# A change to a kernel

A Trainium2 kernel in Tile for eight cores. Each change is traced through the code before it is run; then its result is given, and at the end why.

## The inputs

From the reference program:

~~~python
D_MODEL = 1024
BATCH = 1
SEQ = 512
DEPTH = 1
D_MIX = D_MODEL
C_CONV = D_MIX // 4
C_POOL = D_MIX // 4
C_ATTN = D_MIX - C_CONV - C_POOL
DIFF_HEADS = 4
DIFF_HEAD_DIM = C_ATTN // (2 * DIFF_HEADS)
CONV_WIDTH = 31
POOL_WINDOWS = (2, 4, 8, 16)
POOL_GROUP = C_POOL // len(POOL_WINDOWS)
N_IN = 2 * C_CONV + C_POOL + 3 * C_ATTN
N_EXPERT_GROUPS = 4
EXPERTS_PER_GROUP = 4
N_EXPERTS = N_EXPERT_GROUPS * EXPERTS_PER_GROUP
D_EXPERT = D_MODEL // 4
MOE_TOP_K = 2
ATTN_BLOCK = 128
NORM_EPS = 1e-6
kernel_name = "hymba_conv_pool_diffattn_hmoe"
_drawn_inputs = setup_float32
def setup_float32(seed: int = 0) -> dict:
    key = jax.random.key(0)
    ks = iter(jax.random.split(key, 40))
    L = DEPTH
    def nrm(shape, scale):
        return jax.random.normal(next(ks), shape, jnp.float32) * scale
    def gain(shape):
        return 1.0 + nrm(shape, 0.02)
    return {
        "x": nrm((BATCH, SEQ, D_MODEL), 1.0),
        "attn_norm_g": gain((L, D_MODEL)),
        "w_in": nrm((L, D_MODEL, N_IN), D_MODEL ** -0.5),
        "conv_w": nrm((L, CONV_WIDTH, C_CONV), CONV_WIDTH ** -0.5),
        "conv_b": nrm((L, C_CONV), 0.02),
        "conv_ln_g": gain((L, C_CONV)),
        "conv_ln_b": nrm((L, C_CONV), 0.02),
        "conv_pw_w": nrm((L, C_CONV, C_CONV), C_CONV ** -0.5),
        "conv_pw_b": nrm((L, C_CONV), 0.02),
        "pool_w": nrm((L, len(POOL_WINDOWS), POOL_GROUP, POOL_GROUP), POOL_GROUP ** -0.5),
        "pool_scale": gain((L, C_POOL)),
        "q_norm_g": gain((L, DIFF_HEAD_DIM)),
        "k_norm_g": gain((L, DIFF_HEAD_DIM)),
        "lambda_q1": nrm((L, DIFF_HEAD_DIM), 0.1),
        "lambda_k1": nrm((L, DIFF_HEAD_DIM), 0.1),
        "lambda_q2": nrm((L, DIFF_HEAD_DIM), 0.1),
        "lambda_k2": nrm((L, DIFF_HEAD_DIM), 0.1),
        "attn_sub_norm_g": gain((L, 2 * DIFF_HEAD_DIM)),
        "w_out": nrm((L, D_MIX, D_MODEL), D_MIX ** -0.5),
        "ffn_norm_g": gain((L, D_MODEL)),
        "router_g_w": nrm((L, D_MODEL, N_EXPERT_GROUPS), D_MODEL ** -0.5),
        "router_g_b": nrm((L, N_EXPERT_GROUPS), 0.01),
        "router_e_w": nrm((L, D_MODEL, N_EXPERTS), D_MODEL ** -0.5),
        "router_e_b": nrm((L, N_EXPERTS), 0.01),
        "w_gate": nrm((L, N_EXPERTS, D_MODEL, D_EXPERT), D_MODEL ** -0.5),
        "w_up": nrm((L, N_EXPERTS, D_MODEL, D_EXPERT), D_MODEL ** -0.5),
        "w_down": nrm((L, N_EXPERTS, D_EXPERT, D_MODEL), D_EXPERT ** -0.5),
    }
def setup_float32(seed=0):
    import zlib
    import numpy as np
    out = dict(_drawn_inputs(seed))
    spreads = {}
    factors = {'conv_b': 4.198,
     'conv_ln_g': 26.146,
     'conv_ln_b': 25.375,
     'conv_pw_b': 18.929,
     'pool_scale': 21.121,
     'q_norm_g': 5.093,
     'k_norm_g': 4.612,
     'lambda_k1': 2.715,
     'attn_sub_norm_g': 17.171,
     'router_g_b': 64.0,
     'router_e_b': 54.403,
     'ffn_norm_g': 7.729}
    for name, (base, spread) in spreads.items():
        noise = np.random.default_rng([zlib.crc32(name.encode()), seed]).standard_normal(out[name].shape)
        drawn = base * np.exp(spread * noise) if base else spread * noise
        out[name] = __import__('jax').numpy.asarray(drawn.astype(out[name].dtype))
    for name, factor in factors.items():
        out[name] = (out[name] * factor).astype(out[name].dtype)
    return out
def setup_inputs():
    return {k: jnp.asarray(v).astype(jnp.bfloat16) for k, v in setup_float32(0).items()}
~~~

## The kernel

This version passes the check below. Parts that the changes do not touch are left out, as marked.

~~~python
import numpy as np
import ml_dtypes
import concourse.bass as bass
from concourse import mybir
BF = mybir.dt.bfloat16
F32 = mybir.dt.float32
FR = mybir.dt.float32r
AF = mybir.ActivationFunctionType
ALU = mybir.AluOpType
AX = mybir.AxisListType
ET = mybir.EngineType
EPS = 1e-6
NEG = -1.0e30
MESH = ("core_a", "core_b", "hbm")
def input_shard_spec():
    return {
        "w_gate": (None, MESH, None, None),
        "w_up": (None, MESH, None, None),
        "w_down": (None, MESH, None, None),
    }
def _core_constants():
    c = np.zeros((8, 128, 132), np.float32)
# ... lines 23 to 41 left out
def _sum_selectors():
    s = np.zeros((128, 8, 128), np.float32)
    for R in range(8):
        for i in range(16):
            for j in range(4):
                for h in range(2):
                    s[R * 16 + i, j * 2 + h, h * 64 + 16 * j + i] = 1.0
    return s.astype(ml_dtypes.bfloat16)
def kernel(tc, ins, outs):
# ... lines 51 to 56 left out
    GROUPS = [list(range(8))]
# ... lines 58 to 61 left out
    ):
        def psum(tag, bufs, dtype=F32, shape=None):
            return pp.tile(shape or [128, 512], dtype, name=tag, tag=tag, bufs=bufs)
        def split(name, shape, src, eng=None):
            hi = sb.tile(shape, BF, name=name + "_h")
            lo = sb.tile(shape, BF, name=name + "_l")
            nc.scalar.copy(hi[:], src)
            (eng or nc.vector).tensor_tensor(lo[:], src, hi[:], ALU.subtract)
            return hi, lo
        early = tc.sbuf_pool(name="ea", bufs=1)
        ea = early.__enter__()
        x_sb = [ea.tile([128, 1024], BF, name=f"x{i}") for i in range(4)]
        wqkv = ea.tile([128, 8, 256], BF, name="wqkv")
        wcp = sb.tile([128, 8, 768], BF, name="wcp")
        x_own = sb.tile([128, 1024], BF, name="x_own")
        ident = sb.tile([128, 128], BF, name="ident")
        identf = sb.tile([128, 128], F32, name="identf")
        cst = sb.tile([128, 132], F32, name="cst")
        va = sb.tile([128, 128], BF, name="va")
        vb = sb.tile([128, 128], BF, name="vb")
        vec = sb.tile([128, 128], BF, name="vec")
        sgate = sb.tile([16, 256], BF, name="sgate")
        sel = sb.tile([128, 8, 128], BF, name="sel")
        w_out = sb.tile([128, 8, 1024], BF, name="w_out")
        w_pw = sb.tile([128, 2, 256], BF, name="w_pw")
        w_pool = sb.tile([128, 2, 128], BF, name="w_pool")
        wr = sb.tile([128, 8, 20], BF, name="wr")
        rb = sb.tile([64, 20], BF, name="rb")
        wg = [sb.tile([128, 8, 256], BF, name=f"wg{e}") for e in range(2)]
        wu = [sb.tile([128, 8, 256], BF, name=f"wu{e}") for e in range(2)]
        e1_out = sb.tile([128, 8, 64], F32, name="e1_out")
        hfa = [sb.tile([128, 8, 4, 64], BF, name=f"hfa{i}") for i in range(2)]
        gat = sb.tile([16, 8, 64], BF, name="gat")
        rs = [sb.tile([128, 4, 256], BF, name=f"rs{c}") for c in range(4)]
        fin = [sb.tile([128, 8, 128], BF, name=f"fin{c}") for c in range(4)]
# ... lines 97 to 118 left out
        for n, nm in enumerate(("lambda_q1", "lambda_k1", "lambda_q2", "lambda_k2")):
# ... lines 120 to 125 left out
        for at, nm in ((78, "conv_b"), (80, "conv_ln_g"), (82, "conv_ln_b"), (84, "conv_pw_b"), (86, "pool_scale")):
# ... lines 127 to 143 left out
        tabs = ea.tile([128, 512], F32, name="tabs")
        epst = sb.tile([128, 1], F32, name="epst")
        ones_bf = sb.tile([128, 128], BF, name="ones_bf")
        ones_f = sb.tile([128, 128], F32, name="ones_f")
        eps64 = sb.tile([128, 2, 128], BF, name="eps64")
        epsf = sb.tile([128, 128], F32, name="epsf")
        blkr = sb.tile([128, 128], FR, name="blkr")
        identr = sb.tile([128, 128], FR, name="identr")
        blk = sb.tile([128, 128], F32, name="blk")
        shift = sb.tile([128, 128], BF, name="shift")
        xT = sb.tile([128, 8, 544], BF, name="xT")
        gA = sb.tile([128, 8], F32, name="gA")
        gB = sb.tile([128, 16], F32, name="gB")
        vecT = sb.tile([128, 128], F32, name="vecT")
        wh = ea.tile([128, 8, 256], BF, name="wh")
        wl = ea.tile([128, 8, 256], BF, name="wl")
        wf = ea.tile([128, 8, 128], F32, name="wf")
        st = sb.tile([128, 5, 4], F32, name="st")
        d1 = ea.tile([128, 544], F32, name="d1")
        dg = ea.tile([128, 512], BF, name="dg")
        eps2 = sb.tile([128, 1], F32, name="eps2")
        v_sb = ea.tile([128, 4, 128], FR, name="v_sb")
        qh = ea.tile([128, 512], BF, name="qh")
        ql = ea.tile([128, 512], BF, name="ql")
        kh = ea.tile([128, 2, 2, 256], BF, name="kh")
        o_sb = sb.tile([128, 512], F32, name="o_sb")
        hw = ea.tile([128, 8, 96], F32, name="hw")
        rown = sb.tile([128, 96], F32, name="rown")
        cw = sb.tile([128, 62], BF, name="cw")
        diag = [sb.tile([128, 31, 128], BF, name=f"diag{h}") for h in range(2)]
        p0 = ea.tile([128, 2, 96], F32, name="p0")
        sA = ea.tile([128, 2, 96], F32, name="sA")
        sB = ea.tile([128, 2, 96], F32, name="sB")
        sC = ea.tile([128, 2, 96], F32, name="sC")
        sD = ea.tile([128, 2, 96], F32, name="sD")
        dsum = sb.tile([128, 2, 64], F32, name="dsum")
        hTo = [sb.tile([128, 8, 96], BF, name=f"hTo{q}") for q in range(2)]
        cen = sb.tile([128, 256], F32, name="cen")
        yb, xc, ec, mixP, mixC = (sb.tile([128, 2, 64], F32, name=n) for n in ("yb", "xc", "ec", "mixP", "mixC"))
        xq = sb.tile([128, 2, 64], BF, name="xq")
        rl = sb.tile([128, 64], F32, name="rl")
        oa = sb.tile([128, 4, 64], F32, name="oa")
        oq = sb.tile([128, 4, 64], BF, name="oq")
        ol = sb.tile([128, 256], F32, name="ol")
        mixA = sb.tile([128, 4, 64], F32, name="mixA")
        mixA2 = [sb.tile([128, 4, 64], BF, name=f"mixA{q}") for q in range(2)]
        mixP2 = [sb.tile([128, 2, 64], BF, name=f"mixP{q}") for q in range(2)]
        mixC2 = [sb.tile([128, 2, 64], BF, name=f"mixC{q}") for q in range(2)]
        sc = [sb.tile([128, 2, 64], BF, name=f"sc{q}") for q in range(2)]
        dpl = [sb.tile([128, 2, 64], BF, name=f"dpl{q}") for q in range(2)]
        gpid = nc.gpsimd.partition_id()
        tpid = nc.tensor.partition_id()
        with tc.collective(
            replica_groups=GROUPS,
            shared_outs=[e1_out[:], hfa[0][:], hfa[1][:], gat[:]] + [r[:] for r in rs] + [f[:] for f in fin],
            sems=12,
        ) as cc:
            sm = cc.sems
            def send(at, dst, src, **pat):
                inc = cc.remote_dma_broadcast_einops(dst, src, remote_sem=sm[at], **pat)
                cc.wait_inc(sm[at], inc, acquire=[dst])
            qk = [None, None]
            zv = psum("acc", 1)
            oT = None
            def cols(t, n, w):
                return t.rearrange("p (k o) -> p k o", o=1).to_broadcast([128, n, w])
            trs = {}
            def xpose(i):
                trs[i] = psum("tr", 2, BF, [128, 8, 128])
                for k in range(8):
                    nc.tensor.transpose(trs[i][:, k, :], x_sb[i][:, 128 * k:128 * k + 128], ident[:])
            def xevac(i):
                nc.vector.tensor_copy(xT[:, :, 32 + 128 * i:160 + 128 * i], trs[i][:])
            gram = {}
            def fill(n):
                f = psum("ms", 2)
                for _ in range(n):
                    nc.tensor.matmul(f[:, 0:128], lhsT=warm[:, 0:128], rhs=warm[:, 0:128], start=True, stop=True)
            def rowsum_mm(i):
                if i == 0:
                    gram[0] = psum("mm", 3)
                xs = slice(32 + 128 * i, 160 + 128 * i)
                for k in range(8):
                    nc.tensor.matmul(gram[0][:, 128 * i:128 * i + 128], lhsT=xT[:, k, xs], rhs=xT[:, k, xs], start=(i == 0 and k == 0), stop=(k == 7), skip_group_check=True)
            def rowsum(i):
                nc.vector.tensor_tensor_reduce(dg[:, 128 * i:128 * i + 128], gram[0][:, 128 * i:128 * i + 128], ident[:], 1.0, 1024.0 * EPS, ALU.mult, ALU.add, st[:, 0, i:i + 1])
            def qkproj(h, ks=range(8)):
                if 0 in ks:
                    qk[h] = psum("mm", 3)
                for k in ks:
                    for q, w in enumerate((wh, wl)):
                        nc.tensor.matmul(qk[h][:, 0:256], lhsT=w[:, k, 0:128], rhs=xT[:, k, 32 + 256 * h:288 + 256 * h], start=(k == 0 and q == 0), stop=(k == 7 and q == 1))
            def vproj(q, i):
                for k in range(8):
                    nc.tensor.matmul(zv[:, 128 * i:128 * i + 128], lhsT=xT[:, k, 32 + 128 * i:160 + 128 * i], rhs=(wh, wl)[q][:, k, 128:256], start=(q == 0 and i == 0 and k == 0), stop=(q == 1 and k == 7), skip_group_check=True)
            def vout(i):
                nc.vector.tensor_scalar(v_sb[:, i, :], zv[:, 128 * i:128 * i + 128], st[:, 2, i:i + 1], None, op0=ALU.mult)
            nrm = {}
            def qknorm_a(h):
                sq = wk.tile([128, 256], FR, name="sq")
                nc.scalar.activation(sq[:], qk[h][:, 0:256], AF.Square)
                ssm = psum("ms", 2)
                nc.tensor.matmul(ssm[:, 0:256], lhsT=blkr[:], rhs=sq[:], start=True, stop=False)
                for q in range(2):
                    nc.tensor.matmul(ssm[:, 0:256], lhsT=eps64[:, q, :], rhs=dg[:, 256 * h:256 * h + 256], start=False, stop=(q == 1))
                rr = wk.tile([128, 256], F32, name="rr")
                nc.scalar.activation(rr[:], ssm[:, 0:256], AF.Ln, bias=eps2[:], scale=1.0 / 64)
                nc.scalar.activation(rr[:], rr[:], AF.Exp, scale=-0.5)
                nrm[h] = rr
            def qknorm_b(h):
                hs = slice(256 * h, 256 * h + 256)
                qn = wk.tile([128, 256], F32, name="qn")
                nc.vector.scalar_tensor_tensor(qn[:], qk[h][:, 0:256], gB[:, 8:9], nrm[h][:], ALU.mult, ALU.mult)
                nc.scalar.copy(qh[:, hs], qn[:])
                nc.vector.tensor_tensor(ql[:, hs], qn[:], qh[:, hs], ALU.subtract)
            def qknorm_c(h):
                hs = slice(256 * h, 256 * h + 256)
                ksp = psum("ms", 2)
                nc.tensor.matmul(ksp[:, 0:256], lhsT=shift[:], rhs=qh[:, hs], start=True, stop=True)
                nc.tensor.matmul(ksp[:, 256:512], lhsT=shift[:], rhs=ql[:, hs], start=True, stop=True, skip_group_check=True)
                nc.scalar.copy(kh[:, :, h, :], ksp[:].rearrange("p (q t) -> p q t", q=2))
            def vrstd():
                nc.scalar.activation(st[:, 2, :], st[:, 0, :], AF.Ln, scale=1.0 / 1024)
                nc.scalar.activation(st[:, 2, :], st[:, 2, :], AF.Exp, scale=-0.5)
            def diag_rows():
                for i in range(4):
                    nc.gpsimd.tensor_scalar(d1[:, 32 + 128 * i:160 + 128 * i], identf[:], st[:, 0, i:i + 1], None, op0=ALU.mult)
            att = {}
            def att_s(i):
                n = 128 * (i + 1)
                S = psum("mm", 3)
                khf = kh[:].rearrange("p q h t -> p q (h t)")
                qs = slice(128 * i, 128 * i + 128)
                nc.tensor.matmul(S[:, 0:n], lhsT=qh[:, qs], rhs=khf[:, 0, 0:n], start=True, stop=False)
                nc.tensor.matmul(S[:, 0:n], lhsT=qh[:, qs], rhs=khf[:, 1, 0:n], start=False, stop=False)
                nc.tensor.matmul(S[:, 0:n], lhsT=ql[:, qs], rhs=khf[:, 0, 0:n], start=False, stop=True)
                ss = wk.tile([128, 512], F32, name="ss")
                mx = wk.tile([128, 4], F32, name="mx", bufs=4)
                nc.vector.tensor_tensor_reduce(ss[:, 0:n], S[:, 0:n], tabs[:, 512 - n:512], 1.0, 3.0e38, ALU.add, ALU.min, mx[:, 0:1])
                P = wk.tile([128, 512], FR, name="P")
                nc.scalar.activation(P[:, 0:n], ss[:, 0:n], AF.Exp, bias=mx[:, 0:1], scale=-1.0, accum_out=mx[:, 1:2])
                att[i] = (P, mx)
            def att_t(i):
                P, mx = att[i]
                tp = psum("tr", 2, F32, [128, 4, 128])
                for b in range(i + 1):
                    nc.tensor.matmul(tp[:, b, :], lhsT=P[:, 128 * b:128 * b + 128], rhs=identr[:], start=True, stop=True, skip_group_check=True)
                pT = wk.tile([128, 4, 128], FR, name="pT")
                nc.vector.reciprocal(mx[:, 2:3], mx[:, 1:2])
                D = wk.tile([128, 128], F32, name="D")
                nc.vector.tensor_scalar(D[:], identf[:], mx[:, 2:3], coef[:], op0=ALU.mult, op1=ALU.mult)
                if i < 2:
                    nc.vector.tensor_copy(pT[:, 0:i + 1, :], tp[:, 0:i + 1, :])
                elif i == 2:
                    nc.scalar.copy(pT[:, 0:3, :], tp[:, 0:3, :])
                else:
                    nc.scalar.copy(pT[:, 0:2, :], tp[:, 0:2, :])
                    nc.vector.tensor_copy(pT[:, 2:4, :], tp[:, 2:4, :])
                att[i] = (pT, D)
            def att_o(i):
                pT, D = att[i]
                qs = slice(128 * i, 128 * i + 128)
                bcp = psum("ms", 2)
                nc.tensor.matmul(bcp[:, 0:128], lhsT=ones_f[:], rhs=D[:], start=True, stop=True)
                bcs = wk.tile([128, 128], F32, name="bcs")
                nc.scalar.copy(bcs[:], bcp[:, 0:128])
                for b in range(i + 1):
                    nc.tensor.matmul(oT[:, qs], lhsT=v_sb[:, b, :], rhs=pT[:, b, :], start=(b == 0), stop=(b == i), skip_group_check=True)
                nc.vector.tensor_tensor(o_sb[:, qs], oT[:, qs], bcs[:], ALU.mult)
            lp = sb.tile([128, 2], F32, name="lp")
            le = sb.tile([128, 2], F32, name="le")
            coef = sb.tile([128, 1], F32, name="coef")
            subg = sb.tile([128, 1], F32, name="subg")
            warm = sb.tile([128, 512], BF, name="warm")
            uc = {}
            def conv_h():
                nc.gpsimd.tensor_tensor(hw[:], xT[:, :, bass.ds(gpid * 64, 96)], cols(gA[:], 8, 96), ALU.mult)
                nc.gpsimd.tensor_copy(hTo[0][:], hw[:])
                nc.gpsimd.tensor_tensor(hTo[1][:], hw[:], hTo[0][:], ALU.subtract)
            def conv_vec():
                vpt = psum("ms", 2, BF, [128, 1024])
                nc.tensor.transpose(vpt[:, 0:128], vec[:], ident[:])
                nc.vector.tensor_copy(vecT[:], vpt[:, 0:128])
                nc.vector.tensor_copy(cw[:], vecT[:, 16:78])
            def conv_diag(h, js):
                n = len(js)
                src = cw[:].rearrange("p (j h) -> p j h", h=2)[:, js[0]:js[0] + n, h:h + 1].to_broadcast([128, n, 128])
                nc.gpsimd.affine_select(out=diag[h][:, js[0]:js[0] + n, :], in_=src, pattern=[[0, n], [-1, 128]], compare_op=ALU.is_equal, fill=0.0, base=0, channel_multiplier=1)
            def conv_rstd():
                msx = psum("ms", 2)
                nc.tensor.matmul(msx[:, 0:96], lhsT=ones_f[:], rhs=d1[:, bass.ds(tpid * 64, 96)], start=True, stop=True)
                nc.scalar.activation(rown[:], msx[:, 0:96], AF.Ln, scale=1.0 / 1024)
                nc.scalar.activation(rown[:], rown[:], AF.Exp, scale=-0.5)
            def conv_ag(t):
                if t == 0:
                    uc["ag"] = psum("mm", 3)
                for k in range(8):
                    for q in range(2):
                        nc.tensor.matmul(uc["ag"][:, 96 * t:96 * t + 96], lhsT=wcp[:, k, 128 * t:128 * t + 128], rhs=hTo[q][:, k, :], start=(t == 0 and k == 0 and q == 0), stop=(k == 7 and q == 1), skip_group_check=True)
            def conv_pp(t):
                if t == 0:
                    uc["pp"] = psum("mm", 3)
                for k in range(8):
                    for q in range(2):
                        nc.tensor.matmul(uc["pp"][:, 96 * t:96 * t + 96], lhsT=wcp[:, k, 512 + 128 * t:640 + 128 * t], rhs=hTo[q][:, k, :], start=(t == 0 and k == 0 and q == 0), stop=(k == 7 and q == 1), skip_group_check=True)
            def rb3(n):
                return rown[:].rearrange("p (o t) -> p o t", o=1).to_broadcast([128, n, 96])
            agn = ea.tile([128, 4, 96], F32, name="agn")
            eg = ea.tile([128, 2, 96], F32, name="eg")
            uf = ea.tile([128, 2, 96], F32, name="uf")
            u = [sb.tile([128, 2, 96], BF, name=f"u{q}") for q in range(2)]
            def conv_sig():
                nc.vector.tensor_tensor(agn[:], uc["ag"][:, 0:384].rearrange("p (a t) -> p a t", a=4), rb3(4), ALU.mult)
                nc.vector.tensor_scalar(eg[:], agn[:, 2:4, :], -43.0, None, op0=ALU.max)
                nc.scalar.activation(eg[:], eg[:], AF.Exp, scale=-1.0)
                nc.scalar.activation(eg[:], eg[:], AF.Ln, bias=1.0)
                nc.scalar.activation(eg[:], eg[:], AF.Exp, scale=-1.0)
            def conv_u():
                nc.vector.tensor_tensor(uf[:], agn[:, 0:2, :], eg[:], ALU.mult)
                nc.scalar.copy(u[0][:], uf[:])
                nc.vector.tensor_tensor(u[1][:], uf[:], u[0][:], ALU.subtract)
            def conv_taps(t, js=range(31)):
                if t == 0:
                    uc["cp"] = psum("mm", 3)
                for j in js:
                    for q in range(2):
                        nc.tensor.matmul(uc["cp"][:, 64 * t:64 * t + 64], lhsT=diag[t][:, j, :], rhs=u[q][:, t, 2 + j:66 + j], start=(t == 0 and j == 0 and q == 0), stop=(j == 30 and q == 1), skip_group_check=True)
            with tc.manual_schedule(engines={ET.PE, ET.Activation, ET.DVE, ET.Pool}):
# ... lines 372 to 380 left out
                nc.vector.tensor_copy(eps64[:, 0, :], epsf[:])
                nc.vector.tensor_tensor(eps64[:, 1, :], epsf[:], eps64[:, 0, :], ALU.subtract)
                nc.vector.memset(cen[:, 128:256], -1.0 / 256)
                nc.vector.memset(blk[:], 0.0)
# ... lines 385 to 387 left out
                nc.vector.memset(xT[:, :, 0:32], 0.0)
# ... lines 389 to 397 left out
                def wsplit(k):
                    nc.scalar.activation(wh[:, k, 0:128], wqkv[:, k, 0:128], AF.Copy, scale=gA[:, k:k + 1])
                    nc.vector.scalar_tensor_tensor(wl[:, k, 0:128], wqkv[:, k, 0:128], gA[:, k:k + 1], wh[:, k, 0:128], ALU.mult, ALU.subtract)
# ... lines 401 to 413 left out
                nc.gpsimd.tensor_copy(wh[:, :, 128:256], wf[:])
                nc.gpsimd.tensor_tensor(wl[:, :, 128:256], wf[:], wh[:, :, 128:256], ALU.subtract)
                conv_h()
                qkproj(0)
                rowsum(0)
                rowsum(1)
                qkproj(1, range(4))
                vpb = psum("ms", 2, BF, [128, 1024])
                nc.tensor.transpose(vpb[:, 0:128], vb[:], ident[:])
                nc.vector.tensor_copy(gB[:], vpb[:, 0:16])
                qknorm_a(0)
                rowsum_mm(2)
                rowsum_mm(3)
                qkproj(1, range(4, 8))
                rowsum(2)
                rowsum(3)
                nc.vector.tensor_copy(identf[:], ident[:])
                nc.vector.tensor_scalar(shift[:, 0:64], identf[:, 64:128], -0.125, None, op0=ALU.mult)
                qknorm_b(0)
                nc.vector.tensor_tensor(lp[:, 0:1], gB[:, 9:10], gB[:, 10:11], ALU.mult)
                nc.vector.tensor_tensor(lp[:, 1:2], gB[:, 11:12], gB[:, 12:13], ALU.mult)
                nc.vector.tensor_copy(identr[:], ident[:])
                vproj(0, 0)
                qknorm_a(1)
                vproj(0, 1)
                qknorm_c(0)
                nc.vector.tensor_scalar(tabs[:], tabs[:], cst[:, 0:1], None, op0=ALU.mult)
                diag_rows()
                vproj(0, 2)
                vproj(0, 3)
                lps = psum("ms", 2)
                nc.tensor.matmul(lps[:, 0:2], lhsT=ones_f[:], rhs=lp[:], start=True, stop=True)
                nc.scalar.activation(le[:], lps[:, 0:2], AF.Exp)
                qknorm_b(1)
                att_s(0)
                att_s(1)
                nc.vector.scalar_tensor_tensor(coef[:], le[:, 0:1], 0.2, le[:, 1:2], ALU.add, ALU.subtract)
                nc.vector.scalar_tensor_tensor(coef[:], coef[:], cst[:, 2:3], cst[:, 1:2], ALU.mult, ALU.add)
                conv_vec()
                vproj(1, 0)
                qknorm_c(1)
                for h, js in ((0, range(0, 16)), (0, range(16, 31)), (1, range(0, 16)), (1, range(16, 31))):
                    conv_diag(h, js)
                vrstd()
                vproj(1, 1)
                vproj(1, 2)
                att_t(0)
                att_s(2)
                vproj(1, 3)
                vout(0)
                vout(1)
                att_t(1)
                att_s(3)
                vout(2)
                vout(3)
                conv_rstd()
                oT = psum("acc", 1)
                att_o(0)
                conv_ag(0)
                att_o(1)
                att_t(2)
                conv_ag(1)
                att_t(3)
                att_o(2)
                conv_ag(2)
                att_o(3)
                send(0, e1_out[:], o_sb[:].rearrange("p (s t) -> p s t", s=8), rearrange="R p S t -> S p R t")
                conv_ag(3)
                conv_sig()
                nc.vector.tensor_scalar(cen[:, 0:128], identf[:], 1.0, -1.0 / 256, op0=ALU.mult, op1=ALU.add)
                nc.vector.tensor_scalar(subg[:], gB[:, 13:14], 0.8, None, op0=ALU.mult)
                conv_pp(0)
                conv_pp(1)
                conv_u()
# ... lines 488 to 503 left out
                conv_taps(1, range(16))
                def mix_out(m, hl, at, last=False):
                    for k in range(8):
                        for q in range(2):
                            nc.tensor.matmul(x1v[:, k, :], lhsT=w_out[:, m, 128 * k:128 * k + 128], rhs=hl[q][:, at, :], start=False, stop=(last and q == 1), skip_group_check=True)
# ... lines 509 to 528 left out
                nc.scalar.copy(mixA2[0][:], mixA[:])
# ... lines 530 to 541 left out
                nc.scalar.copy(dpl[0][:], dsum[:])
                nc.vector.tensor_tensor(dpl[1][:], dsum[:], dpl[0][:], ALU.subtract)
                ypp = psum("ms", 2)
                for t in range(2):
                    for q in range(2):
                        nc.tensor.matmul(ypp[:, 64 * t:64 * t + 64], lhsT=w_pool[:, t, :], rhs=dpl[q][:, t, :], start=(t == 0 and q == 0), stop=(q == 1), skip_group_check=True)
# ... lines 548 to 552 left out
                nc.vector.tensor_tensor(mixP[:], ypp[:, 0:128].rearrange("p (a b) -> p a b", a=2), cols(vecT[:, 86:88], 2, 64), ALU.mult)
# ... lines 554 to 558 left out
                nc.scalar.copy(mixP2[0][:], mixP[:])
                nc.vector.tensor_tensor(mixP2[1][:], mixP[:], mixP2[0][:], ALU.subtract)
# ... lines 561 to 570 left out
            wd = [la.tile([128, 2, 1024], BF, name=f"wd{e}") for e in range(2)]
            for e in range(2):
                nc.sync.dma_start(out=wd[e][:], in_=ins["w_down"][0, e].rearrange("(k p) n -> p k n", p=128))
            xsq = la.tile([128, 8, 64], BF, name="xsq")
            nc.scalar.activation(xsq[:], x1v, AF.Square)
            x1g = la.tile([128, 8, 64], F32, name="x1g")
# ... lines 577 to 580 left out
            nl = sb.tile([128, 64], F32, name="nl")
            nc.scalar.activation(nl[:], nps[:, 0:64], AF.Ln, bias=epst[:], scale=1.0 / 1024)
            nc.scalar.activation(nl[:], nl[:], AF.Exp, scale=-0.5)
            hf = [sb.tile([128, 4, 64], BF, name=f"hf{i}") for i in range(2)]
            hfl = [sb.tile([128, 4, 64], BF, name=f"hfl{i}") for i in range(2)]
            hff = [sb.tile([128, 4, 64], F32, name=f"hff{i}") for i in range(2)]
            for i in range(2):
                nc.vector.tensor_tensor(hff[i][:], x1g[:, 4 * i:4 * i + 4, :], nl[:].rearrange("p (o t) -> p o t", o=1).to_broadcast([128, 4, 64]), ALU.mult)
                nc.vector.tensor_copy(hf[i][:], hff[i][:])
                send(1 + i, hfa[i][:], hf[i][:], repeat="R p k t -> S p R k t")
                nc.vector.tensor_tensor(hfl[i][:], hff[i][:], hf[i][:], ALU.subtract)
            xh = la.tile([128, 8, 192], BF, name="xh")
            xl = la.tile([128, 8, 192], BF, name="xl")
# ... lines 594 to 601 left out
            lo = sb.tile([64, 20], F32, name="lo")
            nc.vector.tensor_tensor(lo[:], lg[0:64, 0:20], rb[:], ALU.add)
            r8 = sb.tile([64, 16], F32, name="r8")
            nc.vector.reduce_max(r8[:, 0:1], lo[:, 0:4], axis=AX.X)
            nc.vector.tensor_scalar(r8[:, 1:2], r8[:, 0:1], -1.0, None, op0=ALU.mult)
            gex = sb.tile([64, 4], F32, name="gex")
            nc.scalar.activation(gex[:], lo[:, 0:4], AF.Exp, bias=r8[:, 1:2], accum_out=r8[:, 2:3])
            pen = sb.tile([64, 4], F32, name="pen")
            nc.vector.tensor_scalar(pen[:], lo[:, 0:4], r8[:, 0:1], NEG, op0=ALU.is_lt, op1=ALU.mult)
            lm = sb.tile([64, 4, 4], F32, name="lm")
            nc.vector.tensor_tensor(lm[:], lo[:, 4:20].rearrange("p (g e) -> p g e", g=4), pen[:].rearrange("p (g o) -> p g o", o=1).to_broadcast([64, 4, 4]), ALU.add)
            lm2 = lm[:].rearrange("p g e -> p (g e)")
            m8 = sb.tile([64, 8], F32, name="m8")
            nc.vector.max(m8[:], lm2)
            nc.vector.tensor_scalar(r8[:, 3:4], m8[:, 0:1], -1.0, None, op0=ALU.mult)
            ee = sb.tile([64, 16], F32, name="ee")
            nc.scalar.activation(ee[:], lm2, AF.Exp, bias=r8[:, 3:4])
            gu = sb.tile([64, 16], F32, name="gu")
# ... lines 620 to 622 left out
            gates = sb.tile([64, 16], BF, name="gates")
# ... lines 624 to 626 left out
            with tc.manual_schedule(engines={ET.PE}):
                for e in range(2):
                    for ft in range(2):
                        gp = psum("mm", 3)
                        up = psum("mm", 3)
                        for kk in range(2):
# ... lines 633 to 635 left out
                            if e == 0 and ft == 0 and kk == 0:
                                gtp = psum("tr", 2, BF, [128, 8, 128])
                                nc.tensor.transpose(gtp[0:16, 0, 0:64], gates[:], ident[0:64, 0:64])
                                gT = sb.tile([16, 64], BF, name="gT")
                                nc.vector.tensor_copy(gT[:], gtp[0:16, 0, 0:64])
                                send(3, gat[:], gT[:], repeat="R e t -> S e R t")
                        if e == 0 and ft == 0:
                            for q in range(2):
                                gb = psum("ms", 2)
                                nc.tensor.matmul(gb[:], lhsT=sgate[:, 128 * q:128 * q + 128], rhs=gat[:].rearrange("e r t -> e (r t)"), start=True, stop=True)
                                gs = la.tile([128, 512], BF, name=f"gbc{q}")
                                nc.scalar.copy(gs[:], gb[:])
                                gbc.append(gs)
                        sg = la.tile([128, 512], BF, name="sg", tag="sg", bufs=2)
                        nc.scalar.activation(sg[:], gp[:], AF.Silu)
                        ug = la.tile([128, 512], BF, name="ug", tag="ug", bufs=2)
                        nc.vector.tensor_tensor(ug[:], up[:], gbc[e][:], ALU.mult)
                        a = la.tile([128, 4, 128], BF, name=f"act{e}{ft}")
# ... lines 654 to 657 left out
            for c in range(4):
                ysb = la.tile([128, 4, 256], BF, name="ysb", tag="ysb", bufs=2)
# ... lines 660 to 669 left out
                fp = psum("ms", 2)
                first = True
                for h in range(2):
                    lo_c = 64 if h == 0 else 0
                    for part in (xh, xl):
                        nc.tensor.matmul(fp[:, 0:128], lhsT=part[:, 2 * c + h, lo_c:lo_c + 128], rhs=ident[:], start=first, stop=False)
                        first = False
                for j in range(4):
                    for h in range(2):
                        nc.tensor.matmul(fp[:, 0:128], lhsT=sel[:, 2 * j + h, :], rhs=rs[c][:, j, 128 * h:128 * h + 128], start=False, stop=(j == 3 and h == 1))
                fo = wk.tile([128, 128], BF, name="fo")
# ... lines 681 to 685 left out
            late.__exit__(None, None, None)
~~~

## The check

Each version is built for the chip and then run in the instruction-level simulator with its race detector on. The run must end, and the outputs must be finite and agree with the reference within bounds. A version can fail by a data race, a semaphore race, a deadlock, NaN or inf, wrong values, a read of memory that it has not written, or a refusal by the build. The simulator fills memory that was never written with NaN and refuses most reads of bytes that still belong to an earlier tile. Tile gives a tile its slot at its first write; tiles of one tag take their slots in the order in which the code first writes them, while other ready work may be reordered; a deadlock over slots is found when the kernel is built.

## Change 1, to the kernel above

~~~diff
--- before.py
+++ after.py
@@ -148,6 +148,7 @@
         eps64 = sb.tile([128, 2, 128], BF, name="eps64")
         epsf = sb.tile([128, 128], F32, name="epsf")
         blkr = sb.tile([128, 128], FR, name="blkr")
+        ones_r = sb.tile([128, 128], FR, name="ones_r")
         identr = sb.tile([128, 128], FR, name="identr")
         blk = sb.tile([128, 128], F32, name="blk")
         shift = sb.tile([128, 128], BF, name="shift")
@@ -178,8 +179,10 @@
         sD = ea.tile([128, 2, 96], F32, name="sD")
         dsum = sb.tile([128, 2, 64], F32, name="dsum")
         hTo = [sb.tile([128, 8, 96], BF, name=f"hTo{q}") for q in range(2)]
-        cen = sb.tile([128, 256], F32, name="cen")
-        yb, xc, ec, mixP, mixC = (sb.tile([128, 2, 64], F32, name=n) for n in ("yb", "xc", "ec", "mixP", "mixC"))
+        cen = sb.tile([128, 256], FR, name="cen")
+        cenf = sb.tile([128, 256], F32, name="cenf")
+        yb = sb.tile([128, 2, 64], FR, name="yb")
+        xc, ec, mixP, mixC = (sb.tile([128, 2, 64], F32, name=n) for n in ("xc", "ec", "mixP", "mixC"))
         xq = sb.tile([128, 2, 64], BF, name="xq")
         rl = sb.tile([128, 64], F32, name="rl")
         oa = sb.tile([128, 4, 64], F32, name="oa")
@@ -191,7 +194,7 @@
         mixC2 = [sb.tile([128, 2, 64], BF, name=f"mixC{q}") for q in range(2)]
         sc = [sb.tile([128, 2, 64], BF, name=f"sc{q}") for q in range(2)]
         dpl = [sb.tile([128, 2, 64], BF, name=f"dpl{q}") for q in range(2)]
-        gpid = nc.gpsimd.partition_id()
+        vpid = nc.vector.partition_id()
         tpid = nc.tensor.partition_id()
         with tc.collective(
             replica_groups=GROUPS,
@@ -290,7 +293,7 @@
                     nc.tensor.matmul(tp[:, b, :], lhsT=P[:, 128 * b:128 * b + 128], rhs=identr[:], start=True, stop=True, skip_group_check=True)
                 pT = wk.tile([128, 4, 128], FR, name="pT")
                 nc.vector.reciprocal(mx[:, 2:3], mx[:, 1:2])
-                D = wk.tile([128, 128], F32, name="D")
+                D = wk.tile([128, 128], FR, name="D")
                 nc.vector.tensor_scalar(D[:], identf[:], mx[:, 2:3], coef[:], op0=ALU.mult, op1=ALU.mult)
                 if i < 2:
                     nc.vector.tensor_copy(pT[:, 0:i + 1, :], tp[:, 0:i + 1, :])
@@ -304,7 +307,7 @@
                 pT, D = att[i]
                 qs = slice(128 * i, 128 * i + 128)
                 bcp = psum("ms", 2)
-                nc.tensor.matmul(bcp[:, 0:128], lhsT=ones_f[:], rhs=D[:], start=True, stop=True)
+                nc.tensor.matmul(bcp[:, 0:128], lhsT=ones_r[:], rhs=D[:], start=True, stop=True)
                 bcs = wk.tile([128, 128], F32, name="bcs")
                 nc.scalar.copy(bcs[:], bcp[:, 0:128])
                 for b in range(i + 1):
@@ -317,9 +320,9 @@
             warm = sb.tile([128, 512], BF, name="warm")
             uc = {}
             def conv_h():
-                nc.gpsimd.tensor_tensor(hw[:], xT[:, :, bass.ds(gpid * 64, 96)], cols(gA[:], 8, 96), ALU.mult)
-                nc.gpsimd.tensor_copy(hTo[0][:], hw[:])
-                nc.gpsimd.tensor_tensor(hTo[1][:], hw[:], hTo[0][:], ALU.subtract)
+                nc.vector.tensor_tensor(hw[:], xT[:, :, bass.ds(vpid * 64, 96)], cols(gA[:], 8, 96), ALU.mult)
+                nc.scalar.copy(hTo[0][:], hw[:])
+                nc.vector.tensor_tensor(hTo[1][:], hw[:], hTo[0][:], ALU.subtract)
             def conv_vec():
                 vpt = psum("ms", 2, BF, [128, 1024])
                 nc.tensor.transpose(vpt[:, 0:128], vec[:], ident[:])
@@ -335,11 +338,13 @@
                 nc.scalar.activation(rown[:], msx[:, 0:96], AF.Ln, scale=1.0 / 1024)
                 nc.scalar.activation(rown[:], rown[:], AF.Exp, scale=-0.5)
             def conv_ag(t):
-                if t == 0:
-                    uc["ag"] = psum("mm", 3)
+                nm = "ag" if t > 1 else "av"
+                if t % 2 == 0:
+                    uc[nm] = psum("mm", 3)
+                o = 96 * t
                 for k in range(8):
                     for q in range(2):
-                        nc.tensor.matmul(uc["ag"][:, 96 * t:96 * t + 96], lhsT=wcp[:, k, 128 * t:128 * t + 128], rhs=hTo[q][:, k, :], start=(t == 0 and k == 0 and q == 0), stop=(k == 7 and q == 1), skip_group_check=True)
+                        nc.tensor.matmul(uc[nm][:, o:o + 96], lhsT=wcp[:, k, 128 * t:128 * t + 128], rhs=hTo[q][:, k, :], start=(t % 2 == 0 and k == 0 and q == 0), stop=(k == 7 and q == 1), skip_group_check=True)
             def conv_pp(t):
                 if t == 0:
                     uc["pp"] = psum("mm", 3)
@@ -348,18 +353,20 @@
                         nc.tensor.matmul(uc["pp"][:, 96 * t:96 * t + 96], lhsT=wcp[:, k, 512 + 128 * t:640 + 128 * t], rhs=hTo[q][:, k, :], start=(t == 0 and k == 0 and q == 0), stop=(k == 7 and q == 1), skip_group_check=True)
             def rb3(n):
                 return rown[:].rearrange("p (o t) -> p o t", o=1).to_broadcast([128, n, 96])
-            agn = ea.tile([128, 4, 96], F32, name="agn")
+            agn = ea.tile([128, 2, 96], F32, name="agn")
             eg = ea.tile([128, 2, 96], F32, name="eg")
             uf = ea.tile([128, 2, 96], F32, name="uf")
             u = [sb.tile([128, 2, 96], BF, name=f"u{q}") for q in range(2)]
             def conv_sig():
-                nc.vector.tensor_tensor(agn[:], uc["ag"][:, 0:384].rearrange("p (a t) -> p a t", a=4), rb3(4), ALU.mult)
-                nc.vector.tensor_scalar(eg[:], agn[:, 2:4, :], -43.0, None, op0=ALU.max)
+                gv = uc["ag"][:, 192:384].rearrange("p (a t) -> p a t", a=2)
+                nc.vector.tensor_tensor(agn[:], gv, rb3(2), ALU.mult)
+                nc.vector.tensor_scalar(eg[:], agn[:], -43.0, None, op0=ALU.max)
                 nc.scalar.activation(eg[:], eg[:], AF.Exp, scale=-1.0)
                 nc.scalar.activation(eg[:], eg[:], AF.Ln, bias=1.0)
                 nc.scalar.activation(eg[:], eg[:], AF.Exp, scale=-1.0)
+                nc.vector.tensor_tensor(eg[:], eg[:], rb3(2), ALU.mult)
             def conv_u():
-                nc.vector.tensor_tensor(uf[:], agn[:, 0:2, :], eg[:], ALU.mult)
+                nc.vector.tensor_tensor(uf[:], uc["av"][:, 0:192].rearrange("p (a t) -> p a t", a=2), eg[:], ALU.mult)
                 nc.scalar.copy(u[0][:], uf[:])
                 nc.vector.tensor_tensor(u[1][:], uf[:], u[0][:], ALU.subtract)
             def conv_taps(t, js=range(31)):
@@ -380,11 +387,12 @@
                 nc.vector.memset(epsf[:], EPS / 16)
                 nc.vector.tensor_copy(eps64[:, 0, :], epsf[:])
                 nc.vector.tensor_tensor(eps64[:, 1, :], epsf[:], eps64[:, 0, :], ALU.subtract)
-                nc.vector.memset(cen[:, 128:256], -1.0 / 256)
+                nc.vector.memset(cenf[:, 128:256], -1.0 / 256)
                 nc.vector.memset(blk[:], 0.0)
                 nc.vector.memset(blk[0:64, 0:64], 1.0)
                 nc.vector.memset(blk[64:128, 64:128], 1.0)
                 nc.vector.tensor_copy(blkr[:], blk[:])
+                nc.vector.tensor_copy(ones_r[:], ones_f[:])
                 nc.vector.memset(xT[:, :, 0:32], 0.0)
                 nc.vector.memset(d1[:, 0:32], 1.0 / 128)
                 nc.vector.memset(shift[:], 0.0)
@@ -413,78 +421,79 @@
                 nc.gpsimd.tensor_tensor(wf[:], wqkv[:, :, 128:256], cols(gA[:], 8, 128), ALU.mult)
                 nc.gpsimd.tensor_copy(wh[:, :, 128:256], wf[:])
                 nc.gpsimd.tensor_tensor(wl[:, :, 128:256], wf[:], wh[:, :, 128:256], ALU.subtract)
-                conv_h()
+                rowsum_mm(2)
                 qkproj(0)
                 rowsum(0)
                 rowsum(1)
-                qkproj(1, range(4))
                 vpb = psum("ms", 2, BF, [128, 1024])
                 nc.tensor.transpose(vpb[:, 0:128], vb[:], ident[:])
                 nc.vector.tensor_copy(gB[:], vpb[:, 0:16])
+                qkproj(1, range(4))
+                rowsum_mm(3)
                 qknorm_a(0)
-                rowsum_mm(2)
-                rowsum_mm(3)
+                conv_h()
                 qkproj(1, range(4, 8))
+                qknorm_b(0)
                 rowsum(2)
                 rowsum(3)
+                vproj(0, 0)
                 nc.vector.tensor_copy(identf[:], ident[:])
                 nc.vector.tensor_scalar(shift[:, 0:64], identf[:, 64:128], -0.125, None, op0=ALU.mult)
-                qknorm_b(0)
                 nc.vector.tensor_tensor(lp[:, 0:1], gB[:, 9:10], gB[:, 10:11], ALU.mult)
                 nc.vector.tensor_tensor(lp[:, 1:2], gB[:, 11:12], gB[:, 12:13], ALU.mult)
-                nc.vector.tensor_copy(identr[:], ident[:])
-                vproj(0, 0)
                 qknorm_a(1)
-                vproj(0, 1)
                 qknorm_c(0)
                 nc.vector.tensor_scalar(tabs[:], tabs[:], cst[:, 0:1], None, op0=ALU.mult)
+                vproj(0, 1)
+                qknorm_b(1)
                 diag_rows()
                 vproj(0, 2)
+                att_s(0)
+                att_s(1)
                 vproj(0, 3)
+                qknorm_c(1)
                 lps = psum("ms", 2)
                 nc.tensor.matmul(lps[:, 0:2], lhsT=ones_f[:], rhs=lp[:], start=True, stop=True)
                 nc.scalar.activation(le[:], lps[:, 0:2], AF.Exp)
-                qknorm_b(1)
-                att_s(0)
-                att_s(1)
+                nc.vector.tensor_copy(identr[:], ident[:])
+                conv_vec()
+                vproj(1, 0)
+                att_s(2)
                 nc.vector.scalar_tensor_tensor(coef[:], le[:, 0:1], 0.2, le[:, 1:2], ALU.add, ALU.subtract)
                 nc.vector.scalar_tensor_tensor(coef[:], coef[:], cst[:, 2:3], cst[:, 1:2], ALU.mult, ALU.add)
-                conv_vec()
-                vproj(1, 0)
-                qknorm_c(1)
                 for h, js in ((0, range(0, 16)), (0, range(16, 31)), (1, range(0, 16)), (1, range(16, 31))):
                     conv_diag(h, js)
+                vproj(1, 1)
+                att_t(0)
+                att_s(3)
                 vrstd()
-                vproj(1, 1)
                 vproj(1, 2)
-                att_t(0)
-                att_s(2)
                 vproj(1, 3)
+                att_t(1)
                 vout(0)
                 vout(1)
-                att_t(1)
-                att_s(3)
+                oT = psum("acc", 1)
+                att_o(0)
+                att_o(1)
                 vout(2)
                 vout(3)
+                att_t(2)
                 conv_rstd()
-                oT = psum("acc", 1)
-                att_o(0)
-                conv_ag(0)
-                att_o(1)
-                att_t(2)
-                conv_ag(1)
+                conv_ag(2)
                 att_t(3)
                 att_o(2)
-                conv_ag(2)
+                conv_ag(3)
                 att_o(3)
                 send(0, e1_out[:], o_sb[:].rearrange("p (s t) -> p s t", s=8), rearrange="R p S t -> S p R t")
-                conv_ag(3)
                 conv_sig()
-                nc.vector.tensor_scalar(cen[:, 0:128], identf[:], 1.0, -1.0 / 256, op0=ALU.mult, op1=ALU.add)
-                nc.vector.tensor_scalar(subg[:], gB[:, 13:14], 0.8, None, op0=ALU.mult)
+                conv_ag(0)
+                conv_ag(1)
+                conv_u()
                 conv_pp(0)
                 conv_pp(1)
-                conv_u()
+                nc.vector.tensor_scalar(cenf[:, 0:128], identf[:], 1.0, -1.0 / 256, op0=ALU.mult, op1=ALU.add)
+                nc.vector.tensor_copy(cen[:], cenf[:])
+                nc.vector.tensor_scalar(subg[:], gB[:, 13:14], 0.8, None, op0=ALU.mult)
                 conv_taps(0)
                 nc.vector.tensor_tensor(p0[:], uc["pp"][:, 0:192].rearrange("p (a t) -> p a t", a=2), rb3(2), ALU.mult)
                 nc.gpsimd.tensor_tensor(sA[:, :, 8:96], p0[:, :, 8:96], p0[:, :, 7:95], ALU.add)
@@ -526,6 +535,12 @@
                 vp = psum("mm", 3)
                 for t in range(2):
                     nc.tensor.matmul(vp[:, 0:64], lhsT=ones_bf[:], rhs=xq[:, t, :], start=(t == 0), stop=(t == 1))
+                nc.scalar.copy(dpl[0][:], dsum[:])
+                nc.vector.tensor_tensor(dpl[1][:], dsum[:], dpl[0][:], ALU.subtract)
+                ypp = psum("ms", 2)
+                for t in range(2):
+                    for q in range(2):
+                        nc.tensor.matmul(ypp[:, 64 * t:64 * t + 64], lhsT=w_pool[:, t, :], rhs=dpl[q][:, t, :], start=(t == 0 and q == 0), stop=(q == 1), skip_group_check=True)
                 nc.scalar.copy(mixA2[0][:], mixA[:])
                 nc.vector.tensor_tensor(mixA2[1][:], mixA[:], mixA2[0][:], ALU.subtract)
                 nc.scalar.activation(rl[:], vp[:, 0:64], AF.Ln, bias=epst[:], scale=1.0 / 256)
@@ -539,25 +554,19 @@
                 nc.scalar.activation(ec[:], ec[:], AF.Exp, scale=-1.0)
                 nc.scalar.activation(ec[:], ec[:], AF.Ln, bias=1.0)
                 nc.scalar.activation(ec[:], ec[:], AF.Exp, scale=-1.0)
-                nc.scalar.copy(dpl[0][:], dsum[:])
-                nc.vector.tensor_tensor(dpl[1][:], dsum[:], dpl[0][:], ALU.subtract)
-                ypp = psum("ms", 2)
-                for t in range(2):
-                    for q in range(2):
-                        nc.tensor.matmul(ypp[:, 64 * t:64 * t + 64], lhsT=w_pool[:, t, :], rhs=dpl[q][:, t, :], start=(t == 0 and q == 0), stop=(q == 1), skip_group_check=True)
+                nc.vector.tensor_tensor(mixP[:], ypp[:, 0:128].rearrange("p (a b) -> p a b", a=2), cols(vecT[:, 86:88], 2, 64), ALU.mult)
+                nc.scalar.copy(mixP2[0][:], mixP[:])
+                nc.vector.tensor_tensor(mixP2[1][:], mixP[:], mixP2[0][:], ALU.subtract)
                 mix_out(6, mixA2, 2)
                 mix_out(7, mixA2, 3)
                 nc.vector.tensor_tensor(xc[:], xc[:], ec[:], ALU.mult)
                 nc.scalar.copy(sc[0][:], xc[:])
                 nc.vector.tensor_tensor(sc[1][:], xc[:], sc[0][:], ALU.subtract)
-                nc.vector.tensor_tensor(mixP[:], ypp[:, 0:128].rearrange("p (a b) -> p a b", a=2), cols(vecT[:, 86:88], 2, 64), ALU.mult)
                 pwp = psum("ms", 2)
                 for t in range(2):
                     for k in range(2):
                         for q in range(2):
                             nc.tensor.matmul(pwp[:, 64 * t:64 * t + 64], lhsT=w_pw[:, k, 128 * t:128 * t + 128], rhs=sc[q][:, k, :], start=(t == 0 and k == 0 and q == 0), stop=(k == 1 and q == 1), skip_group_check=True)
-                nc.scalar.copy(mixP2[0][:], mixP[:])
-                nc.vector.tensor_tensor(mixP2[1][:], mixP[:], mixP2[0][:], ALU.subtract)
                 nc.vector.tensor_tensor(mixC[:], pwp[:, 0:128].rearrange("p (a b) -> p a b", a=2), cols(vecT[:, 84:86], 2, 64), ALU.add)
                 nc.scalar.copy(mixC2[0][:], mixC[:])
                 nc.vector.tensor_tensor(mixC2[1][:], mixC[:], mixC2[0][:], ALU.subtract)
@@ -584,10 +593,12 @@
             hf = [sb.tile([128, 4, 64], BF, name=f"hf{i}") for i in range(2)]
             hfl = [sb.tile([128, 4, 64], BF, name=f"hfl{i}") for i in range(2)]
             hff = [sb.tile([128, 4, 64], F32, name=f"hff{i}") for i in range(2)]
+            nlb = nl[:].rearrange("p (o t) -> p o t", o=1).to_broadcast([128, 4, 64])
             for i in range(2):
-                nc.vector.tensor_tensor(hff[i][:], x1g[:, 4 * i:4 * i + 4, :], nl[:].rearrange("p (o t) -> p o t", o=1).to_broadcast([128, 4, 64]), ALU.mult)
-                nc.vector.tensor_copy(hf[i][:], hff[i][:])
+                nc.vector.tensor_tensor(hf[i][:], x1g[:, 4 * i:4 * i + 4, :], nlb, ALU.mult)
                 send(1 + i, hfa[i][:], hf[i][:], repeat="R p k t -> S p R k t")
+            for i in range(2):
+                nc.gpsimd.tensor_tensor(hff[i][:], x1g[:, 4 * i:4 * i + 4, :], nlb, ALU.mult)
                 nc.vector.tensor_tensor(hfl[i][:], hff[i][:], hf[i][:], ALU.subtract)
             xh = la.tile([128, 8, 192], BF, name="xh")
             xl = la.tile([128, 8, 192], BF, name="xl")
@@ -655,7 +666,7 @@
                             a[:].rearrange("p j (r i) -> p r j i", i=16), ug[:].rearrange("p (r j i) -> p r j i", j=4, i=16),
                             sg[:].rearrange("p (r j i) -> p r j i", j=4, i=16), ALU.mult)
                         act.append(a)
-            for c in range(4):
+            def down(c):
                 ysb = la.tile([128, 4, 256], BF, name="ysb", tag="ysb", bufs=2)
                 for jj in range(2):
                     yp = psum("mm", 3)
@@ -667,13 +678,17 @@
                     else:
                         nc.vector.tensor_copy(ysb[:, 2:4, :], yp[:].rearrange("p (a b) -> p a b", a=2))
                 send(4 + c, rs[c][:], ysb[:], rearrange="R (S i) j d -> S (R i) j d")
-                fp = psum("ms", 2)
+            fps = {}
+            def resid(c):
+                fps[c] = psum("ms", 2)
                 first = True
                 for h in range(2):
                     lo_c = 64 if h == 0 else 0
                     for part in (xh, xl):
-                        nc.tensor.matmul(fp[:, 0:128], lhsT=part[:, 2 * c + h, lo_c:lo_c + 128], rhs=ident[:], start=first, stop=False)
+                        nc.tensor.matmul(fps[c][:, 0:128], lhsT=part[:, 2 * c + h, lo_c:lo_c + 128], rhs=ident[:], start=first, stop=False)
                         first = False
+            def collect(c):
+                fp = fps[c]
                 for j in range(4):
                     for h in range(2):
                         nc.tensor.matmul(fp[:, 0:128], lhsT=sel[:, 2 * j + h, :], rhs=rs[c][:, j, 128 * h:128 * h + 128], start=False, stop=(j == 3 and h == 1))
@@ -683,4 +698,17 @@
                 for h in range(2):
                     dst = out[0, :, 256 * c + 128 * h:256 * c + 128 * h + 128].rearrange("(r t) d -> t r d", t=64)
                     nc.sync.dma_start(out=dst, in_=fin[c][64 * h:64 * h + 64, :, :])
+            with tc.manual_schedule(engines={ET.PE, ET.Pool, ET.DVE, ET.Activation}):
+                down(0)
+                down(1)
+                resid(0)
+                collect(0)
+                down(2)
+                resid(1)
+                collect(1)
+                down(3)
+                resid(2)
+                collect(2)
+                resid(3)
+                collect(3)
             late.__exit__(None, None, None)
~~~

### Trace

**Step 1. The hunks in order.**
- `ones_r`: new FR tile of 128x128 in `sb`. `cen` and `yb` become FR; `cenf` is a new F32 tile.
- `gpid` gives way to `vpid`. `conv_h` moves from Pool to DVE and ACT, touching `hw` and `hTo`.
- `D` becomes FR, and `bcp` multiplies it by `ones_r`.
- `conv_ag` splits one "mm" tile into `uc["av"]` (t = 0, 1) and `uc["ag"]` (t = 2, 3). `agn` shrinks to two planes; `conv_sig` and `conv_u` follow.
- `cen` is filled through `cenf`, and `ones_r` is copied from `ones_f`.
- The attention sequence is reordered, touching tags "mm", "ms", "tr" and "acc" and the work tiles P, pT, D.
- The pool projection (`dpl`, `ypp`, `mixP`, `mixP2`) moves earlier.
- `hf` is written straight from `x1g`; `hff` moves to Pool.
- The tail loop becomes `down`, `resid`, `collect` under a four-engine manual schedule.

**Step 2. FR operands.** Is each FR matmul paired with FR? `ones_r` meets `D`, and both are FR, written by DVE copy and `tensor_scalar`. `cen` is filled by `nc.vector.tensor_copy(cen[:], cenf[:])`, after both halves of `cenf` are written (memset for 128:256, `tensor_scalar` for 0:128). The matmul of `cen` with `yb` and the write of `ones_f` are in left-out lines and are not guessed at.

**Step 3. `conv_h` on DVE.** The dynamic read covers columns 64·vpid to 64·vpid+96. At core 0 that is 0:96, at core 3 it is 192:288, and at core 7 it is 448:544. `xT` has 544 columns, so the last read ends exactly at its edge. The old call stood earlier in the code and read the same range, so the writes of `xT` precede it. `hTo[0]` on ACT waits for `hw`; `hTo[1]` on DVE waits for that copy. ACT reaches it after `qknorm_a(0)`, whose `dg[:, 0:256]` comes from `rowsum(0)` and `rowsum(1)`, earlier on DVE. No cycle there. Any left-out use of `gpid` cannot be judged.

**Step 4. Gram bank.** `rowsum_mm(2)` now precedes `rowsum(0)`. Only i = 0, k = 0 carries `start`, so i = 2 writes columns 256:384, whose bits are still clear, and overwrites at k = 0. The PSUM page of the Trainium skill describes exactly this: without the first-matmul flag, a clear bit means overwrite. Columns 0:256 are untouched.

**Step 5. Key and query halves.** Does `att_s(1)` read keys before `qknorm_c(1)`? It reads `khf[:, q, 0:256]`, which is h = 0 only, written by `qknorm_c(0)`. `att_s(2)` reads 0:384 and comes after `qknorm_c(1)`. `tabs` is scaled before `att_s(0)`, `identr` and `coef` are written before `att_t(0)`, and `shift[:, 0:64]` before `qknorm_c(0)`. Each read has its writer earlier.

**Step 6. "mm", three slots.** From gram to cp the order is gram, qk0, qk1, S0, S1, S2, S3, ag, av, pp, cp. S0 takes the slot freed by `qknorm_b(0)`, S1 the one freed by `rowsum(3)`, S2 waits for `qknorm_b(1)`; all are earlier on DVE. S3 waits for the reduce of S0, ag for S1, av for S2, pp for S3, and cp for the `agn` read in `conv_sig`. All those releases precede the request in DVE order.

**Step 7. `P`, with `att_s(2)` before `att_t(0)`.** Three P tiles are now asked for before the first is consumed, and the `wk` default is in left-out lines. If it is two, P2 on ACT waits for the PE matmuls of `att_t(0)`. Between `att_s(2)` and those matmuls PE holds only `vproj(1, 1)`, which needs nothing from ACT after P2. P3 likewise waits for `att_t(1)`, with only `vproj(1, 2)` and `vproj(1, 3)` between on PE. With two slots this is a stall, not a cycle.

**Step 8. "acc", one slot.** `zv = psum("acc", 1)` and `oT = psum("acc", 1)` share a single slot. `oT` gets it at its first write, the matmul in `att_o(0)`:
`nc.tensor.matmul(oT[:, qs], lhsT=v_sb[:, b, :], rhs=pT[:, b, :], ...)`.
Before that, every access of `zv` must be finished. Its readers are `vout(0)` to `vout(3)`:
`nc.vector.tensor_scalar(v_sb[:, i, :], zv[:, 128 * i:128 * i + 128], ...)`.
Formerly all four stood before `oT`. The new order is `vout(0)`, `vout(1)`, `oT = psum("acc", 1)`, `att_o(0)`, `att_o(1)`, `vout(2)`, `vout(3)`.

Does anything hold `vout(2)` behind `att_o(0)`? The block is `tc.manual_schedule(engines={ET.PE, ET.Activation, ET.DVE, ET.Pool})`, so DVE keeps code order. `att_o(0)` ends on DVE with
`nc.vector.tensor_tensor(o_sb[:, qs], oT[:, qs], bcs[:], ALU.mult)`.
By hand:
- PE, `att_o(0)`: `bcp` runs. The `oT` matmul at i = 0, b = 0 asks for the slot; `zv` columns 256:512 are still to be read, so it waits for `vout(3)`.
- ACT copies `bcs` and is not stuck on this.
- DVE: `vout(0)` and `vout(1)` are done. The `o_sb[:, 0:128]` product waits for the `oT` matmul.
- DVE: `vout(2)` and `vout(3)` stand behind that product and behind the one for 128:256.

The chain is `oT` matmul, then release of `zv`, then `vout(3)`, then the `o_sb` product, then the `oT` matmul. It is a closed cycle.

**Step 9. Can the cycle open?** A second "acc" slot would open it, but both calls pass `bufs` = 1. Reordering `vout(2)` ahead of the product would open it, but DVE is in the manual set. The data alone would permit progress: `att_o(0)` needs only `v_sb[:, 0, :]` and `att_o(1)` only blocks 0 and 1. The slot needs all of `zv` released, however, and not just those columns. The cycle stands on every core, whatever the timing.

**Step 10. Gate and convolution.** `ag` starts at t = 2 and fills 192:384; `av` starts at t = 0 and fills 0:192. `gv` reads 192:384. The product is av·(sigmoid·rown), equal to the former (av·rown)·sigmoid. `conv_rstd` precedes it.

**Step 11. Pool projection and `hf`.** `ypp` takes an "ms" slot until `mixP`, which comes before `pwp`. `hff` on Pool reads `x1g` and `nl`, both SBUF, so the ban on GpSimd touching PSUM is respected. `hfl` waits for both.

**Step 12. Tail.** The "ms" order is `fps[0]`, `fps[1]`, `fps[2]`, `fps[3]`; each is collected before the next `resid`, so two slots suffice. `collect(0)` waits on data sent in `down(0)`, earlier in the code on every core. No cycle shows in the printed lines.

**Step 13. Weighing.** The single certain fault is step 8: moving `vout(2)` and `vout(3)` behind `att_o(1)` leaves the one "acc" slot held by `zv` while in-order DVE waits for `oT`. Slot deadlocks are found when the kernel is built, so this should appear before any value, race or NaN could. The unseen lines (`ones_f`, `yb`, the `wk` default) do not affect it. The forecast is a deadlock.

Verdict before the run: it deadlocks (chance of passing: 3 in 100).

### Result

The version deadlocked.

~~~text
concourse.bass_interp.DeadlockException: Deadlock detected!
Tile acc_624 (needed by I-629, InstMatmult from kernel.py::314) is waiting for a slot of tag 'acc' (without tag= or offset=, a tile's tag is its name) of pool 'ps' (bufs=1); all of that tag's slots are held by acc_268.
If the tiles on a line above must be live at the same time, raise bufs= for their tag or give some of them another tag.
Core 0, ins I-630, InstTensorTensor from kernel.py::315 deadlocked waiting for instruction I-629, InstMatmult from kernel.py::314 to complete in instruction I-630
Core 0, ins I-632, InstMatmult from kernel.py::310 deadlocked waiting for instruction I-629, InstMatmult from kernel.py::314 to start in instruction I-632
Core 0, ins I-634, InstTensorCopy from kernel.py::312 deadlocked waiting for instruction I-632, InstMatmult from kernel.py::310 to complete in instruction I-634
Core 0, ins I-635, InstMatmult from kernel.py::314 deadlocked waiting for instruction I-630, InstTensorTensor from kernel.py::315 to complete in instruction I-635
Core 0, ins I-635, InstMatmult from kernel.py::314 deadlocked waiting for instruction I-632, InstMatmult from kernel.py::310 to start in instruction I-635
Core 0, ins I-636, InstMatmult from kernel.py::314 deadlocked waiting for instruction I-630, InstTensorTensor from kernel.py::315 to complete in instruction I-636
Core 0, ins I-636, InstMatmult from kernel.py::314 deadlocked waiting for instruction I-635, InstMatmult from kernel.py::314 to start in instruction I-636
Core 0, ins I-637, InstTensorTensor from kernel.py::315 deadlocked waiting for instruction I-634, InstTensorCopy from kernel.py::312 to complete in instruction I-637
Core 0, ins I-637, InstTensorTensor from kernel.py::315 deadlocked waiting for instruction I-636, InstMatmult from kernel.py::314 to complete in instruction I-637
Core 0, ins I-637, InstTensorTensor from kernel.py::315 deadlocked waiting for instruction I-630, InstTens
~~~

## Trying a fix

Step 8 found this fault. acc_624 is `oT`, acc_268 is `zv`; I-629 is the first `oT` matmul of `att_o(0)` and I-630 its `o_sb` product. `vout(2)` and `vout(3)` must precede both on DVE; the printed message is cut after the I-637 lines.

~~~diff
--- before.py
+++ after.py
@@ -473,9 +473,9 @@
                 vout(0)
                 vout(1)
+                vout(2)
+                vout(3)
                 oT = psum("acc", 1)
                 att_o(0)
                 att_o(1)
-                vout(2)
-                vout(3)
                 att_t(2)
                 conv_rstd()
~~~

All four reads of `zv` now precede the first write of `oT` on in-order DVE. `vproj(1, 3)` and `vrstd()` already stand before them, so no new wait closes a cycle, and no tile or byte is added. What remains is a fault hidden by the first: the rounding of `D` and `yb` to FR, or slots in the left-out lines of the tail. Both look unlikely, so a pass is expected. Chance of passing: 84 in 100.

The patched version passed the check.

The run confirms that the order of the four `vout` calls was the fault, and that no second fault the check can see stood behind it; the patched version was not run on a chip. The patch cures the fault and keeps the rest of the change. It gives up only the place of `vout(2)` and `vout(3)` behind `att_o(1)`, which one "acc" slot cannot allow while DVE keeps code order. I-629 is a PE instruction, so on DVE only I-630 has to stand behind `vout(2)` and `vout(3)`. The forecast's risk in the tail rested on left-out lines.

## Why change 1 failed

A tile's first write waits until the tile that holds its slot has been used for the last time, whatever columns the new write needs. That the slot is given at the first write comes from the notes on the check, and the message shows the wait for it; the order of the `vout` calls, which the printed message does not name, comes from the code. Before the change all four stood ahead of `oT = psum("acc", 1)`, and that protected these lines.

On a chip. The build stops while the instructions are being ordered, so no program exists and nothing reaches a chip.

The trace in hindsight. Step 8 decided it, by running PE and DVE in code order against the single "acc" slot; step 9 looked for ways out. Step 8 holds, and so does step 9's conclusion. Its remark that moving `vout(2)` ahead of the product would open the cycle is false: `vout(3)` reads `zv` too, so both would have to move. In step 8 "ACT copies `bcs`" holds for `att_o(0)`, the item being run; the message adds that the second copy, I-634, was stuck behind I-632. Step 7 rests on the left-out `wk` default, and steps 2 and 3 on left-out lines for `ones_f`, `yb` and `gpid`. The patched version keeps those parts of the change, so its pass clears the doubts in steps 2 to 7 and 10 to 12 as far as the check sees.

To carry over. When a reorder moves the last readers of a tile whose tag has one slot, check that on their own manually scheduled engine none of them stands behind an instruction that waits, directly or through other engines, for the first write of the next tile of that tag.
